# A change to a kernel

A Trainium2 kernel in raw Bass. Each change is traced through the code before it is run; then its result is given, and at the end why.

## The inputs

From the reference program:

~~~python
D_MODEL = 1024
BATCH = 1
SEQ = 256
DEPTH = 2
CHUNK = 64
Q_BLOCK = 128
PLE_DIM = 256
MLA_HEADS = 16
MLA_Q_LORA = D_MODEL // 2
MLA_KV_LORA = D_MODEL // 4
MLA_NOPE = 128
MLA_ROPE = 64
MLA_V = 128
ROPE_THETA = 10000.0
GLA_HEADS = 4
GLA_QK = D_MODEL // 2
GLA_VD = D_MODEL
GLA_DK = GLA_QK // GLA_HEADS
GLA_DV = GLA_VD // GLA_HEADS
GLA_GATE_RANK = 16
GLA_TAU = 16.0
D_FF = 2816
CONV_W = 3
N_MLA = (DEPTH + 1) // 2
N_GLA = DEPTH // 2
DN_ALPHA = (2 * DEPTH) ** 0.25
DN_BETA = (8 * DEPTH) ** -0.25
EPS = 1e-5
NEG_INF = -1e30
N_META = 16
N_A = DEPTH // 2
N_B = DEPTH - N_A
N_HEADS = 8
HEAD_DIM = D_MODEL // N_HEADS
CONV_WIDTH = 3
BLOCK = 128
PAD = (-N_META) % BLOCK
LN_EPS = 1e-5
DEEPNORM_ALPHA = (2 * DEPTH) ** 0.25
DEEPNORM_BETA = (8 * DEPTH) ** -0.25
NEG_INF_2 = -1e30
_drawn_inputs = setup_inputs
def setup_inputs(seed=0):
    out = dict(first_inputs(seed))
    for name, value in second_inputs(seed + 1).items():
        if name != "x":
            out[name + "_2"] = value
    return out
def setup_inputs(seed=0):
    import zlib
    import numpy as np
    out = dict(_drawn_inputs(seed))
    spreads = {}
    factors = {'mla_q_norm': 8.0,
     'mla_kv_norm': 8.0,
     'mla_w_uk': 2.784,
     'gla_b_a': 5.992,
     'gla_o_norm': 33.534,
     'ln1_g': 3.667,
     'ln1_b': 3.928,
     'ln2_g': 3.893,
     'ln2_b': 3.982,
     'ffn_conv_b': 8.0,
     'ple_b_gate': 54.844,
     'f_bias_2': 60.552}
    for name, (base, spread) in spreads.items():
        noise = np.random.default_rng([zlib.crc32(name.encode()), seed]).standard_normal(out[name].shape)
        drawn = base * np.exp(spread * noise) if base else spread * noise
        out[name] = __import__('jax').numpy.asarray(drawn.astype(out[name].dtype))
    for name, factor in factors.items():
        out[name] = (out[name] * factor).astype(out[name].dtype)
    return out
~~~

## The kernel

This version passes the check below. Parts that the changes do not touch are left out, as marked.

~~~python
from contextlib import ExitStack
import numpy as np
import concourse.bass as bass
from concourse import mybir
F32 = mybir.dt.float32
F32R = mybir.dt.float32r
I32 = mybir.dt.int32
ALU = mybir.AluOpType
ACT = mybir.ActivationFunctionType
AX_X = mybir.AxisListType.X
P = 128
D = 1024
KD = D // P
SEQ = 256
META = 16
T = META + SEQ
TOK = slice(META, T)
# ... lines 18 to 21 left out
SLOTS = 7
AHEAD = 4
CHUNK = 64
# ... lines 25 to 33 left out
PHASES = [("mla_in", 7), ("mla_qr", 2), ("mla_qn", 4), ("mla_kn", 2), ("mla_v", 2), ("mla_mid", 10), ("mla_oa", 8), ("mla_ob", 8)]
# ... lines 35 to 49 left out
def mla_source(half, what, i):
    return 7 + 10 * half + MLA_HALF[what] + i
# ... lines 52 to 59 left out
for _i, _s in enumerate(["init", "ln0", "ln1", "ple0", "ln2", "ln3", "ple1", "ln4", "ln5", "ln6", "ln7", "ln8"]):
# ... lines 61 to 73 left out
NPAR = 0
# ... lines 75 to 79 left out
NCON = 0
# ... lines 81 to 83 left out
def token_blocks(cw):
    if cw.start:
        return [(META, P), (META + P, P)]
# ... lines 87 to 93 left out
def ffn_cols(f):
    return slice(0, T) if f in (2, 3) else TOK
def build(nc, stream, xT, metaT, pT, pos, params, consts, causal, wa2, out):
    ctx = ExitStack()
    with ctx:
        def sb(name, shape, dt=F32):
            return ctx.enter_context(nc.sbuf_tensor(name, shape, dt))
        def sem(name):
            return ctx.enter_context(nc.semaphore(name))
        raw_at = -(-nc.sbuf_base // 32) * 32
        raw = sb("raw", [P, SLOTS, UNIT])
        w_hi = sb("w_hi", [P, SLOTS, UNIT], F32R)
        w_lo = nc.alloc_sbuf_tensor_at("w_lo", [P, SLOTS, UNIT], F32R, offset=raw_at)
        x = sb("x", [P, KD, T])
        y = sb("y", [P, KD, T])
        a_hi = sb("a_hi", [P, KD, T], F32R)
        a_lo = sb("a_lo", [P, KD, T], F32R)
# ... lines 111 to 120 left out
        par = sb("par", [P, NPAR])
        con = sb("con", [P, NCON])
# ... lines 123 to 126 left out
        icol = sb("icol", [P, 4], I32)
        ps = ctx.enter_context(nc.psum_tensor("ps", [P, 8, 512], F32))
# ... lines 129 to 135 left out
        ident = con[:, CCOL["ident"]:CCOL["ident"] + P]
        suffix = con[:, CCOL["suffix"]:CCOL["suffix"] + P]
        swap = con[:, CCOL["swap"]:CCOL["swap"] + P]
        chunk_of = con[:, CCOL["chunk_of"]:CCOL["chunk_of"] + 2]
        def pcol(name, i=0):
            return par[:, COL[name] + i:COL[name] + i + 1]
        def ccol(name):
            return con[:, CCOL[name]:CCOL[name] + 1]
# ... lines 144 to 181 left out
        posi = view(tmp, 1664, SEQ).bitcast(I32)
# ... lines 183 to 188 left out
        g_aT = view(tmp, 0, SEQ)
        g_S = view(tmp, 256, 4, 256)
        g_dec = view(tmp, 1280, 4, 4)
        g_bn = view(tmp, 1296, 8, 6)
        g_mv = view(tmp, 1344, 8, 2)
        g_rstd = view(tmp, 1360, 2, 4)
        vT = view(tmp, 0, 2, T)
        mask_a = view(tmp, 544, 416)
        sm_a = view(tmp, 544, 3, 416)
        pt_a = view(tmp, 1792, 2, 384)
        ptm_a = view(tmp, 2560, 2, SEQ)
        row_mean = cols[:, 20:23]
        row_var = cols[:, 24:27]
        row_c = cols[:, 28:32]
        cq_col = view(cols, 44, 2, 8)
        w_landed = [sem(f"w_landed{i}") for i in range(SLOTS)]
# ... lines 205 to 212 stand in the diff
        meta_split = sem("meta_split")
        h_hi_ready = sem("h_hi_ready")
        h_split = sem("h_split")
        act_step = sem("act_step")
        dve_step = sem("dve_step")
        pool_step = sem("pool_step")
        y_ready = sem("y_ready")
        sq_ready = sem("sq_ready")
        sums_ready = sem("sums_ready")
        stats_ready = sem("stats_ready")
        mean_ready = sem("mean_ready")
        rstd_ready = sem("rstd_ready")
        mean_spread = sem("mean_spread")
        rstd_spread = sem("rstd_spread")
        down_tile = sem("down_tile")
        var_ready = sem("var_ready")
# ... lines 229 to 303 left out
        c_ready = sem("c_ready")
        v_zeroed = sem("v_zeroed")
        q_spread = sem("q_spread")
        mask_ready = sem("mask_ready")
        cq_ready = sem("cq_ready")
        cq_copied = sem("cq_copied")
        aq_copied = sem("aq_copied")
        cols_of = {name: slice(0, T) if name in ("ffn2", "conv", "ffn3") else TOK for name in LN}
        pooled_of = {name: 7 if name.startswith("ffn") else 6 for name in LN}
        def each_unit(phase, body, n=None, first=0):
            n = n or dict(PHASES)[phase]
            base = BASE[phase] + first
            for i in range(n):
                body(base + i, (base + i) % BANKS, i, i // 2, i % BANKS)
        block = ctx.enter_context(nc.Block())
        @block.sync
        def _(sp):
# ... lines 321 to 328 stand in the diff
                load(u)
            for n in range(KD):
                sp.wait_ge(x_ready, 9 * (KD - 1) + n + 1)
                sp.dma_start(out[n * P:(n + 1) * P, :], x[:, n, TOK]).then_inc(out_done, 16)
            sp.wait_ge(out_done, 16 * KD)
        @block.scalar
        def _(act):
            def hi(u):
                if u < UNITS:
                    act.wait_ge(w_landed[u % SLOTS], 16 * (u // SLOTS + 1))
                    nc.scalar.activation(w_hi[:, u % SLOTS, :], raw[:, u % SLOTS, :], ACT.Copy).then_inc(w_hi_ready, 1)
            def hi_next(u):
                hi(u + AHEAD)
            steps = [0]
            def link(ins):
                steps[0] += 1
                ins.then_inc(act_step, 1)
# ... lines 346 to 355 left out
            def warm(func):
                spare(func)
            def layer_norm(k, cw, after=None):
                blocks, rows = len(token_blocks(cw)), token_blocks(cw)[0][1]
                act.wait_ge(var_ready, k + 1)
                nc.scalar.activation(row_var[0:rows, 0:blocks], row_var[0:rows, 0:blocks], ACT.Sqrt).then_inc(std_ready, 1)
                if after is not None:
                    hi_next(after)
                for n in range(KD):
# ... lines 365 to 368 left out
                    if k < 9:
                        nc.scalar.activation(a_hi[:, n, cw], y[:, n, cw], ACT.Identity, scale=pcol("ln_g", KD * k + n),
                                             bias=pcol("ln_b", KD * k + n)).then_inc(x_hi_ready, 1)
            def exponentials(a, w0, w1, sm):
                at = 4 * (a % 2)
                act.wait_ge(maxed, a + 1)
                for b, part in ((0, slice(0, w0)), (1, slice(w0, w0 + w1))):
# ... lines 376 to 378 left out
            def ffn(f):
# ... lines 380 to 382 left out
                def up(u, slot, i, j, r):
                    jb = r // 2
                    if conv:
                        act.wait_ge(unit_done, u + 1)
                        tap, done = ((f_tg, gate_tap), (f_tu, up_tap))[r % 2]
                        nc.scalar.activation(tap[:, jb, 0:n_cols], ps[:, slot, 0:n_cols], ACT.Identity,
                                             scale=par[:, bass.ds(COL["conv_w"] + (3 * f + 2) * 2 * NF + i, 1)],
                                             bias=par[:, bass.ds(COL["conv_b"] + f * 2 * NF + i, 1)]).then_inc(done, 1)
# ... lines 391 to 400 left out
                    if r % 2 == 1:
                        act.wait_ge(h_ready, f * NF + j + 1)
                        nc.scalar.activation(h_hi[:, bass.ds(j, 1), cw], f_h[:, jb:jb + 1, 0:n_cols],
                                             ACT.Copy).then_inc(h_hi_ready, 1)
                def down(u, slot, i, j, r):
                    hi_next(u)
                warm(ACT.Gelu_apprx_tanh if conv else ACT.Silu)
                each_unit(f"up{f}", up)
                warm(ACT.Sqrt)
# ... lines 410 to 413 left out
                each_unit(f"down{f}", down, 10)
                squares(k, range(4), cw)
                hi_next(BASE[f"down{f}"] + 10)
                each_unit(f"down{f}", down, 10, 11)
# ... lines 418 to 426 left out
            def projected(l, i):
                u = BASE[f"proj{l}"] + i
                act.wait_ge(unit_done, u + 1)
                for b in range(2):
                    two = pp[:, 4 * i + 2 * b:4 * i + 2 * b + 2, :].rearrange("p a b -> p (a b)")
                    nc.scalar.activation(two, ps[:, 4 + b, :], ACT.Copy).then_inc(pp_copied, 1)
            def embedding(l):
                warm(ACT.Sigmoid)
                u = BASE[f"gate{l}"]
                for n in range(KD):
# ... lines 437 to 440 left out
                    for m in ([n - 1] if 0 < n < KD - 1 else [n - 1, n] if n else []):
                        act.wait_ge(px_ready, KD * l + m + 1)
                        nc.scalar.activation(b_hi[:, m, TOK], x[:, m, TOK], ACT.Copy).then_inc(x_hi_ready, 1)
                    hi_next(u + n)
            def load_p(l):
                act.dma_start(p_raw, pT[l].rearrange("(k p) t -> p k t", p=P)).then_inc(in_p, 16)
            def split_p(l):
                act.wait_ge(in_p, 16 * (l + 1))
                for n in range(2):
                    nc.scalar.activation(b_hi[:, n, TOK], p_raw[:, n, :], ACT.Copy).then_inc(p_hi, 1)
            def plain(phase, k, cw, per=1):
                early = 3 if per == 1 else 0
                for i in range(early):
                    hi_next(BASE[phase] + i)
                last = dict(PHASES)[phase] - 1
                for i in range(last + 1):
                    if early <= i < last or i == last and per > 1:
                        hi_next(BASE[phase] + i)
                    if i == last - 1 and per == 1:
# ... lines 460 to 480 stand in the diff
                if n < 6:
                    nc.scalar.activation(c_raw[:, n, :], ps[:, (u + n) % BANKS, 0:SEQ], ACT.Copy).then_inc(c_copied, 1)
                    nc.scalar.activation(c_sq[:, n, :], ps[:, (u + n) % BANKS, 0:SEQ], ACT.Square).then_inc(c_copied, 1)
                else:
                    nc.scalar.activation(kr_raw, ps[:, (u + n) % BANKS, 0:SEQ], ACT.Copy).then_inc(c_copied, 1)
                if n < 6:
                    hi_next(u + n)
                if n == 2:
                    act.wait_ge(rope_arg, 1)
                    nc.scalar.activation(sinT, sinT, ACT.Sin).then_inc(rope_tab, 1)
                    nc.scalar.activation(cosT, cosT, ACT.Sin).then_inc(rope_tab, 1)
                    warm(ACT.Sqrt)
            act.wait_ge(c_var, 2)
            nc.scalar.activation(row_c, row_c, ACT.Sqrt).then_inc(c_std, 1)
            for n in range(6):
                act.wait_ge(c_normed, n + 1)
                nc.scalar.activation(b_hi[:, n, TOK], c_raw[:, n, :], ACT.Copy).then_inc(c_hi, 1)
            hi_next(u + 6)
            def two_tiles(dst, i, bank):
                return nc.scalar.activation(dst[:, 2 * i:2 * i + 2, :].rearrange("p a b -> p (a b)"), ps[:, bank, :], ACT.Copy)
# ... lines 501 to 510 left out
            def mla_value(u, i, banks):
                act.wait_ge(unit_done, u + 1)
                for m in range(2):
                    nc.scalar.activation(vm[:, m, 512 * i:512 * i + 512], ps[:, banks[m], :], ACT.Copy).then_inc(v_copied, 1)
            warm(ACT.Exp)
# ... lines 516 to 533 left out
            for i in range(18):
# ... lines 535 to 549 left out
                if i < 16:
# ... lines 551 to 553 left out
                    nc.scalar.activation(pt_m[:, i % 2, :], ps[:, 6, 0:384], ACT.Copy).then_inc(turned_sb, 1)
                if 1 <= i <= 16:
                    act.wait_ge(mixed, i)
                    nc.scalar.activation(h_hi[:, i - 1, TOK], ps[:, 7, 0:SEQ], ACT.Copy).then_inc(h_hi_ready, 1)
            warm(ACT.Sqrt)
# ... lines 559 to 566 left out
            act.dma_start(g_wa2[0:32, :], wa2).then_inc(in_wa2, 16)
# ... lines 568 to 576 left out
            for m in range(2):
                nc.scalar.activation(g_k[:, m, :], ps[:, m, :], ACT.Copy).then_inc(gk_copied, 1)
# ... lines 579 to 588 left out
            for m in range(2):
                nc.scalar.activation(g_v[:, m, 0:512], ps[:, 2 + m, :], ACT.Copy).then_inc(gv_copied, 1)
# ... lines 591 to 599 left out
            for m in range(2):
                nc.scalar.activation(g_v[:, m, 512:1024], ps[:, m, :], ACT.Copy).then_inc(gv_copied, 1)
            for i in range(4):
                u = BASE["gla_q"] + i
                act.wait_ge(unit_done, u + 1)
                nc.scalar.activation(g_q[:, i, :], ps[:, (u + 2) % BANKS, 0:SEQ], ACT.Copy, scale=GLA_SCALE).then_inc(gq_copied, 1)
                hi_next(u)
            def gate_r(n):
                act.wait_ge(unit_done, BASE["gla_r"] + n + 1)
                nc.scalar.activation(g_rs[:, n, :], ps[:, n % 2, 0:SEQ],
                                     ACT.Copy if n in (3, 4) else ACT.Silu).then_inc(gr_ready, 1)
# ... lines 611 to 613 left out
            def gla_high(t):
                act.wait_ge(go_h, t + 1)
                nc.scalar.activation(h_hi[:, t, TOK], g_h[:, t, :], ACT.Copy).then_inc(h_hi_ready, 1)
            for n in range(6):
# ... lines 618 to 621 left out
                if n == 2:
                    warm(ACT.Sqrt)
# ... lines 624 to 637 left out
            warm(ACT.Sqrt)
# ... lines 639 to 647 left out
            layer_norm(LN["ffn2"], slice(0, T))
            for i in range(24):
                u, n = BASE["conv_in"] + i, i // 3
                act.wait_ge(unit_done, u + 1)
                if i % 3 == 0:
                    nc.scalar.activation(f_tg[:, n % 2, :], ps[:, u % BANKS, 0:T], ACT.Copy).then_inc(cg_copied, 1)
                hi_next(u)
                if i % 3 == 2:
                    act.wait_ge(hc_ready, n + 1)
                    nc.scalar.activation(h_hi[:, n, :], f_h[:, n % 2, :], ACT.Copy).then_inc(h_hi_ready, 1)
            plain("conv_out", LN["conv"], slice(0, T))
            layer_norm(LN["conv"], slice(0, T))
            ffn(3)
            layer_norm(LN["ffn3"], slice(0, T))
            for n in range(8):
                u = BASE["kv_k"] + n
                act.wait_ge(unit_done, u + 1)
                nc.scalar.activation(k_sh[:, n, :], ps[:, u % BANKS, 0:T], ACT.Copy).then_inc(ks_copied, 1)
                hi_next(u)
            for n in range(8):
# ... lines 668 to 671 left out
                nc.scalar.activation(vT[:, n % 2, :], ps[:, u % BANKS, 0:T], ACT.Copy).then_inc(vT_copied, 1)
# ... lines 673 to 680 left out
            act.dma_start(mask_a, causal).then_inc(in_causal, 16)
            ffn(4)
            layer_norm(LN["ffn4"], TOK)
            warm(ACT.Exp)
            def query(n):
                u = BASE["att_q"] + n
                act.wait_ge(unit_done, u + 1)
                nc.scalar.activation(a_q[:, n, :], ps[:, ATT_Q_BANK[n], 0:SEQ], ACT.Copy, scale=ATT_SCALE).then_inc(aq_copied, 1)
# ... lines 689 to 691 left out
            for i in range(-2, 9):
# ... lines 693 to 699 left out
                if 0 <= i < 8:
# ... lines 701 to 703 left out
                    nc.scalar.activation(pt_a[:, a % 2, :], ps[:, 6 + a % 2, 0:384], ACT.Copy).then_inc(turned_sb, 1)
                    nc.scalar.activation(ptm_a[:, a % 2, :], ps[:, 2 + a % 2, SEQ:512], ACT.Copy).then_inc(turned_sb, 1)
                if 1 <= i:
                    act.wait_ge(mixed, a)
                    nc.scalar.activation(h_hi[:, i - 1, TOK], ps[:, 2 + (a - 1) % 2, 0:SEQ], ACT.Copy).then_inc(h_hi_ready, 1)
            warm(ACT.Sqrt)
# ... lines 710 to 747 left out
        def _(dve):
            def lo(u):
                if u < UNITS:
                    dve.wait_ge(w_hi_ready, u + 1)
                    nc.vector.tensor_tensor(w_lo[:, u % SLOTS, :], raw[:, u % SLOTS, :], w_hi[:, u % SLOTS, :].bitcast(F32),
                                            ALU.subtract).then_inc(w_lo_ready, 1)
            def lo_next(u):
                lo(u + AHEAD)
# ... lines 756 to 763 left out
            def layer_norm(k, cw, split):
                n_cols = cw.stop - cw.start
                blocks, rows = len(token_blocks(cw)), token_blocks(cw)[0][1]
                mean, spread = row_mean[0:rows, 0:blocks], row_var[0:rows, 0:blocks]
                def summed(bank, base):
                    return ps[0:rows, bank, base:base + blocks * P].rearrange("p (b w) -> p b w", w=P)[:, :, 0]
# ... lines 770 to 796 left out
                for n in range(KD):
                    if k < 9:
                        dve.wait_ge(x_hi_ready, X_SPLIT[split] + n + 1)
                        if n == 0:
                            dve.wait_ge(dve_step, made)
                        nc.vector.tensor_tensor(a_lo[:, n, cw], x[:, n, cw], a_hi[:, n, cw].bitcast(F32),
                                                ALU.subtract).then_inc(x_split, 1)
# ... lines 804 to 837 left out
            def ffn(f):
# ... lines 839 to 842 left out
                def taps(t, jb, slot, i, dve_count):
                    w = COL["conv_w"] + 3 * f * 2 * NF
                    nc.vector.scalar_tensor_tensor(t[:, jb, 1:SEQ], ps[:, slot, 0:SEQ - 1],
                                                   par[:, bass.ds(w + 2 * NF + i, 1)], t[:, jb, 1:SEQ],
                                                   ALU.mult, ALU.add).then_inc(tapped, 1)
                    dve.wait_ge(tapped, dve_count)
                    return nc.vector.scalar_tensor_tensor(t[:, jb, 2:SEQ], ps[:, slot, 0:SEQ - 2],
                                                          par[:, bass.ds(w + i, 1)], t[:, jb, 2:SEQ], ALU.mult, ALU.add)
# ... lines 851 to 877 left out
                if f == 4:
                    dve.wait_ge(in_causal, 16)
# ... lines 880 to 889 left out
                def evict(half, n):
                    if n < 3:
                        dve.wait_ge(down_tile, 6 * f + 3 * half + n + 1)
                    else:
                        dve.wait_ge(unit_done, BASE[f"down{f}"] + 11 * half + 11)
                    residual(LN[f"ffn{f}"], 4 * half + n, 4 * (1 - half) + n, cw)
                each_unit(f"down{f}", down, 10)
# ... lines 897 to 900 left out
                if conv:
                    each_unit(f"down{f}", down, 10, 11)
# ... lines 903 to 907 left out
                else:
                    each_unit(f"down{f}", down, 9, 11)
# ... lines 910 to 919 left out
            def embedding(l):
# ... lines 921 to 923 left out
                for n in range(KD):
# ... lines 925 to 929 left out
                    for m in ([n - 1] if 0 < n < KD - 1 else [n - 1, n] if n else []):
                        dve.wait_ge(x_hi_ready, X_SPLIT[f"ple{l}"] + m + 1)
                        nc.vector.tensor_tensor(b_lo[:, m, TOK], x[:, m, TOK], b_hi[:, m, TOK].bitcast(F32),
                                                ALU.subtract).then_inc(x_split, 1)
                lo_next(u + KD - 1)
            def values(n):
                dve.wait_ge(vt_turned, n + 1)
                dve.wait_ge(v_zeroed, 1)
                nc.vector.tensor_copy(v_sh[0:META, 0, n * P:(n + 1) * P], ps[0:META, 4 + n % 2, 0:P]).then_inc(vs_copied, 1)
# ... lines 939 to 945 left out
            def plain(phase, k, cw, per=1):
                n_units = dict(PHASES)[phase]
                early = 3 if per == 1 else 0
                for i in range(early):
                    lo_next(BASE[phase] + i)
                for i in range(n_units):
                    u = BASE[phase] + i
                    if i % per == per - 1:
                        ahead = i >= 5
                        for back in reversed(range(per)):
                            if ahead:
                                lo_next(u - back)
                        dve.wait_ge(unit_done, u + 1)
                        residual(k, i // per, (u - per + 1) % BANKS, cw)
                        for back in reversed(range(per)):
                            if i - back >= early and not ahead:
                                lo_next(u - back)
# ... lines 963 to 971 stand in the diff
            for u in range(1, AHEAD):
                lo(u)
            u = BASE["mla_in"]
            lo_next(u)
            dve.wait_ge(in_con, 16)
            dve.wait_ge(in_pos, 48)
            link(nc.vector.tensor_copy(posf, posi))
            link(nc.vector.tensor_scalar(cosT, posf, ccol("inv_freq"), None, ALU.mult))
            link(nc.vector.tensor_scalar(rope_a, cosT, float(1 / TWO_PI), MAGIC, ALU.mult, ALU.add))
            link(nc.vector.tensor_scalar(rope_a, rope_a, -MAGIC, None, ALU.add))
            for part in (6.28125, 1.93500518798828125e-3, float(TWO_PI - 6.28125 - 1.93500518798828125e-3)):
                link(nc.vector.scalar_tensor_tensor(cosT, rope_a, -part, cosT, ALU.mult, ALU.add))
            link(nc.vector.tensor_scalar(sinT, cosT, 3.1415925, -3.1415925, ALU.min, ALU.max))
            link(nc.vector.tensor_scalar(rope_b, cosT, float(np.pi / 2), float(TWO_PI), ALU.is_gt, ALU.mult))
            link(nc.vector.scalar_tensor_tensor(cosT, cosT, float(np.pi / 2), rope_b, ALU.add, ALU.subtract))
            nc.vector.tensor_scalar(cosT, cosT, 3.1415925, -3.1415925, ALU.min, ALU.max).then_inc(rope_arg, 1)
            lo_next(u + 1)
            link(nc.vector.tensor_scalar(posi, posi, 6, None, ALU.arith_shift_right))
            link(nc.vector.tensor_scalar(icol[:, 2:4], icol[:, 0:2], 6, None, ALU.arith_shift_right))
            nc.vector.tensor_copy(posf, posi)
            link(nc.vector.tensor_copy(cols[:, 40:42], icol[:, 2:4]))
            nc.vector.tensor_scalar(mask_m[:, 0:P], posf[:, 0:P], cols[:, 40:41], NEG, ALU.is_gt, ALU.mult)
            link(nc.vector.tensor_scalar(mask_m[:, P:384], posf, cols[:, 41:42], NEG, ALU.is_gt, ALU.mult))
            lo_next(u + 2)
            dve.wait_ge(rope_tab, 2)
            link(nc.vector.tensor_scalar(sinT, sinT, ccol("rope_sign"), None, ALU.mult))
            dve.wait_ge(meta_split, 1)
            nc.vector.tensor_tensor(b_lo[:, :, 0:META], x[:, :, 0:META], b_hi[:, :, 0:META].bitcast(F32),
                                    ALU.subtract).then_inc(meta_lo, 1)
            for n in range(3, 6):
                lo_next(u + n)
            dve.wait_ge(c_sums, 1)
            c_summed = ps[:, 6, :].rearrange("p (b w) -> p b w", w=P)[:, :, 0]
            nc.vector.tensor_scalar(row_c[:, 0:2], c_summed[:, 0:2], 1.0 / 512, EPS, ALU.mult, ALU.add).then_inc(c_var, 1)
            nc.vector.tensor_scalar(row_c[:, 2:4], c_summed[:, 2:4], 1.0 / 256, EPS, ALU.mult, ALU.add).then_inc(c_var, 1)
# ... lines 1007 to 1012 stand in the diff
                    nc.vector.scalar_tensor_tensor(c_raw[:, n, :], c_raw[:, n, :], g, ps[:, 6, SEQ * (n // 4):SEQ * (n // 4 + 1)],
                                                   ALU.mult, ALU.mult).then_inc(c_normed, 1)
                if n > 0:
                    dve.wait_ge(c_hi, n)
                    nc.vector.tensor_tensor(b_lo[:, n - 1, TOK], c_raw[:, n - 1, :], b_hi[:, n - 1, TOK].bitcast(F32),
                                            ALU.subtract).then_inc(c_split, 1)
            lo_next(BASE["mla_in"] + 6)
            dve.wait_ge(kr_swapped, 1)
            dve.wait_ge(c_copied, 13)
            dve.wait_ge(c_split, 6)
            nc.vector.tensor_tensor(kr_raw, kr_raw, cosT, ALU.mult)
            link(nc.vector.tensor_tensor(qr_t[:, 0, :], ps[:, 7, 0:SEQ], sinT, ALU.mult))
            dve.wait_ge(zeroed, 3)
            nc.vector.tensor_tensor(krm[0:64, 0, :], kr_raw[0:64, :], qr_t[0:64, 0, :], ALU.add).then_inc(kr_ready, 1)
            nc.vector.tensor_tensor(krm[64:P, 1, :], kr_raw[64:P, :], qr_t[64:P, 0, :], ALU.add).then_inc(kr_ready, 1)
            def rope(half, i, bank):
                dve.wait_ge(qr_swapped, 2 * half + i + 1)
# ... lines 1030 to 1126 left out
            def head_gate(m, t):
                dve.wait_ge(go_turned, m + 1)
                dve.wait_ge(gr_ready, R_SILU[t])
                rows = slice(m * P, (m + 1) * P)
                return nc.vector.scalar_tensor_tensor(g_h[:, t, rows], ps[:, (6, 4)[m] + t // 4, (t % 4) * P:(t % 4 + 1) * P],
                                                      pcol("o_norm", t), g_rs[:, t, rows], ALU.mult, ALU.mult)
# ... lines 1133 to 1175 left out
            layer_norm(LN["ffn2"], slice(0, T), "ln4")
# ... lines 1177 to 1195 left out
            plain("conv_out", LN["conv"], slice(0, T))
            layer_norm(LN["conv"], slice(0, T), "ln5")
            ffn(3)
            layer_norm(LN["ffn3"], slice(0, T), "ln6")
# ... lines 1200 to 1248 left out
        def _(pe):
            def three(dst, wh, wl, xh, xl, first, last):
                nc.tensor.matmul(dst, wh, xh, start=first, stop=False, skip_group_check=True)
                nc.tensor.matmul(dst, wh, xl, start=False, stop=False, skip_group_check=True)
                return nc.tensor.matmul(dst, wl, xh, start=False, stop=last, skip_group_check=True)
            def tile(u, t):
                return w_hi[:, u % SLOTS, t * P:(t + 1) * P], w_lo[:, u % SLOTS, t * P:(t + 1) * P]
            def keep_busy(n, bank=5):
                for _ in range(n):
                    nc.tensor.matmul(ps[:, bank, 0:P], ones[:, :], ones[:, :], start=True, stop=True, skip_group_check=True)
            def whole(cw, src_hi, src_lo, shift=0):
                def body(u, slot, i, j, r):
                    pe.wait_ge(w_lo_ready, u + 1)
                    for k in range(KD):
                        ins = three(ps[:, (slot + shift) % BANKS, 0:cw.stop - cw.start], *tile(u, k), src_hi[:, k, cw], src_lo[:, k, cw],
                                    k == 0, k == KD - 1)
                    ins.then_inc(unit_done, 1)
                return body
            def opening(phase, cw, src_hi, src_lo, split, count, n_units):
                base = BASE[phase]
                pe.wait_ge(w_lo_ready, base + n_units)
# ... lines 1270 to 1276 left out
            def stream_product(phase, cw, src_hi, src_lo, x_stage, n_units=3):
                opening(phase, cw, src_hi, src_lo, x_split, X_SPLIT[x_stage], n_units)
                each_unit(phase, whole(cw, src_hi, src_lo), dict(PHASES)[phase] - n_units, n_units)
            def sums(k, cw, pooled):
                blocks = token_blocks(cw)
                rows = blocks[0][1]
                def column(which, src, first=False, last=False):
                    bank, base = ((6, 0), sum_place(cw))[which]
                    for j, (at, _) in enumerate(blocks):
                        ins = nc.tensor.matmul(ps[0:rows, bank, base + j * P:base + (j + 1) * P], src[:, at:at + rows], ones[:, :],
                                               start=first and j == 0, stop=last, skip_group_check=True)
# ... lines 1288 to 1299 left out
            def spread(k, cw, bank, row, ready, done):
                blocks = token_blocks(cw)
                rows = blocks[0][1]
                pe.wait_ge(ready, k + 1)
                for j, (at, _) in enumerate(blocks):
                    ins = nc.tensor.transpose(ps[:, bank, at - cw.start:at - cw.start + rows],
                                              row[0:rows, j:j + 1].to_broadcast([rows, P]), ident[0:rows, 0:rows])
# ... lines 1307 to 1314 left out
            def spread_c(t):
# ... lines 1316 to 1318 left out
                nc.tensor.matmul(ps[:, 4 + t % 4, 0:T], ident[:, t:t + 1].to_broadcast([P, P]), neg_c,
                                 start=True, stop=True, skip_group_check=True).then_inc(q_spread, 1)
            def turn_c():
                pe.wait_ge(mask_ready, 8)
                for b in range(2):
                    ins = nc.tensor.matmul(ps[:, 4, 8 * b:8 * b + 8], cum_c[0:8, META + b * P:META + (b + 1) * P], ident[0:8, 0:8],
                                           start=True, stop=True, skip_group_check=True)
                ins.then_inc(cq_ready, 1)
            def ffn(f, src_hi, src_lo, x_stage):
# ... lines 1328 to 1330 left out
                opening(f"up{f}", cw, src_hi, src_lo, x_split, X_SPLIT[x_stage], 3)
                for i in range(3, 2 * NF):
                    u = BASE[f"up{f}"] + i
                    whole(cw, src_hi, src_lo)(u, u % BANKS, i, i // 2, i % BANKS)
# ... lines 1335 to 1340 left out
                for half in range(2):
                    bank = 4 * (1 - half)
                    def down(u, slot, i, j, r):
                        pe.wait_ge(w_lo_ready, u + 1)
                        if half == 0:
# ... lines 1346 to 1352 left out
                    u = BASE[f"down{f}"] + 11 * half
                    pe.wait_ge(w_lo_ready, u + 1)
                    pe.wait_ge(h_split, base + (2 if half == 0 else NF))
# ... lines 1356 to 1360 left out
                    closing = (1, 2 if f in CONV_FFNS else 3)[half]
                    each_unit(f"down{f}", down, 10 - closing, 11 * half + 1)
                    u += 11 - closing
                    pe.wait_ge(w_lo_ready, u + closing)
# ... lines 1365 to 1375 left out
            def project(l, i, quarters):
                u = BASE[f"proj{l}"] + i
                pe.wait_ge(w_lo_ready, u + 1)
                pe.wait_ge(p_split, 2 * (l + 1))
                if i:
                    pe.wait_ge(pp_copied, 4 * l + 1 + quarters[0] // 2)
                for q in quarters:
                    dst = ps[:, 4 + q // 2, (q % 2) * SEQ:(q % 2 + 1) * SEQ]
                    for k in range(2):
                        ins = three(dst, *tile(u, 2 * q + k), b_hi[:, k, TOK], b_lo[:, k, TOK], k == 0, k == 1)
                if q == 3:
                    ins.then_inc(unit_done, 1)
            def wide(phase, cw, k, h_count):
                opening(phase, cw, h_hi, h_lo, h_split, h_count - KD, 4)
                for i in range(4, 8):
                    u = BASE[phase] + i
                    pe.wait_ge(y_ready, KD * k + i - 3)
                    whole(cw, h_hi, h_lo)(u, u % BANKS, i, i // 2, i % BANKS)
# ... lines 1394 to 1400 stand in the diff
                    ins = nc.tensor.matmul(ps[:, 6, (at + b) * P:(at + b + 1) * P], acc[:, tokens:tokens + P], ones[:, :],
                                           start=True, stop=True, skip_group_check=True)
            ins.then_inc(c_sums, 1)
            pe.wait_ge(c_copied, 13)
            pe.wait_ge(in_con, 16)
            nc.tensor.matmul(ps[:, 7, 0:SEQ], swap, kr_raw, start=True, stop=True).then_inc(kr_swapped, 1)
            keep_busy(2)
            pe.wait_ge(c_rstd, 1)
            for j in range(4):
                ins = nc.tensor.transpose(ps[:, 6, j * P:(j + 1) * P], row_c[:, j:j + 1].to_broadcast([P, P]), ident)
            ins.then_inc(c_spread, 1)
            keep_busy(6)
            def mla_query(u, bank, fresh=False):
                pe.wait_ge(w_lo_ready, u + 1)
                for q in range(2):
                    for k in range(4):
                        if fresh and q == 0:
# ... lines 1418 to 1421 left out
            def mla_swap(half, i, bank):
                pe.wait_ge(qr_copied, 2 * half + i + 1)
                nc.tensor.matmul(ps[:, bank, :], swap, qr_raw[:, 2 * i:2 * i + 2, :].rearrange("p a b -> p (a b)"),
                                 start=True, stop=True).then_inc(qr_swapped, 1)
            def mla_key(u, banks):
                pe.wait_ge(w_lo_ready, u + 1)
# ... lines 1428 to 1432 left out
            def mla_value(u, banks):
                pe.wait_ge(w_lo_ready, u + 1)
                for m in range(2):
                    tokens = slice(META + m * P, META + (m + 1) * P)
                    for k in range(2):
                        w = slice(512 * k, 512 * k + 512)
                        ins = three(ps[:, banks[m], :], b_hi[:, 4 + k, tokens], b_lo[:, 4 + k, tokens],
                                    w_hi[:, u % SLOTS, w], w_lo[:, u % SLOTS, w], k == 0, k == 1)
                ins.then_inc(unit_done, 1)
            def mla_scores(t):
# ... lines 1443 to 1445 left out
                for b, at, width in ((0, 0, P), (1, P, SEQ)):
                    block_q = slice(b * P, (b + 1) * P)
                    dst = ps[:, 4 + t % 2, at:at + width]
                    nc.tensor.matmul(dst, qn[:, slot, block_q], kn[:, slot, 0:width], start=True, stop=False,
                                     skip_group_check=True)
                    ins = nc.tensor.matmul(dst, qr[:, slot // 2, block_q], krm[:, t % 2, 0:width], start=False, stop=True,
                                           skip_group_check=True)
# ... lines 1453 to 1463 left out
            def mla_mix(t):
# ... lines 1465 to 1467 left out
                v = slice((t % 8) * P, (t % 8 + 1) * P)
                nc.tensor.matmul(ps[:, 7, 0:SEQ], vm[:, 0, v], pt_m[:, t % 2, 0:SEQ], start=True, stop=False,
                                 skip_group_check=True)
                nc.tensor.matmul(ps[:, 7, P:SEQ], vm[:, 1, v], pt_m[:, t % 2, SEQ:384], start=False, stop=True,
                                 skip_group_check=True).then_inc(mixed, 1)
            def mla_out(u, part, bank):
                pe.wait_ge(w_lo_ready, u + 1)
# ... lines 1475 to 1583 left out
            ffn(0, a_hi, a_lo, "ln0")
# ... lines 1585 to 1590 left out
            stream_product("gate0", TOK, a_hi, a_lo, "ln1")
            pe.wait_ge(pp_copied, 4)
            opening("gla_a", TOK, b_hi, b_lo, x_split, X_SPLIT["ple0"], 1)
            def by_token(phase, i, first_bank):
                u = BASE[phase] + i
                slot = u % BANKS
                pe.wait_ge(w_lo_ready, u + 1)
                for kk in range(2):
                    k = 2 * (i % 4) + kk
                    for m in range(2):
                        tokens = slice(META + m * P, META + (m + 1) * P)
                        w = slice(512 * kk, 512 * kk + 512)
                        ins = three(ps[:, first_bank + m, :], b_hi[:, k, tokens], b_lo[:, k, tokens],
                                    w_hi[:, u % SLOTS, w], w_lo[:, u % SLOTS, w], k == 0, k == KD - 1)
# ... lines 1605 to 1608 left out
            pe.wait_ge(in_wa2, 16)
# ... lines 1610 to 1618 left out
            for m in range(2):
                for hd in range(4):
                    ins = nc.tensor.matmul(ps[:, 4, hd * 4 + 2 * m:hd * 4 + 2 * m + 2], g_la[:, m, hd * P:(hd + 1) * P],
                                           chunk_of, start=True, stop=True, skip_group_check=True)
# ... lines 1623 to 1626 left out
            def update(c):
                m, rows = c // 2, slice(CHUNK * (c % 2), CHUNK * (c % 2 + 1))
                if c > 0:
                    pe.wait_ge(state_ready, c)
                for hd in range(4):
                    ins = nc.tensor.matmul(ps[:, 4 + hd // 2, (hd % 2) * 256:(hd % 2 + 1) * 256],
                                           g_k[rows, m, hd * P:(hd + 1) * P], g_v[rows, m, hd * 256:(hd + 1) * 256],
                                           start=True, stop=True, skip_group_check=True)
                ins.then_inc(upd_ready, 1)
            def read_state(c):
                m, rows = c // 2, slice(CHUNK * (c % 2), CHUNK * (c % 2 + 1))
                pe.wait_ge(state_ready, c + 1)
                for hd in range(4):
                    ins = nc.tensor.matmul(ps[rows, (6, 2)[m] + hd // 2, (hd % 2) * 256:(hd % 2 + 1) * 256],
                                           g_q[:, hd, CHUNK * c:CHUNK * (c + 1)], g_S[:, hd, :],
                                           start=True, stop=True, skip_group_check=True)
# ... lines 1643 to 1651 left out
            def gate_r(n):
# ... lines 1653 to 1655 left out
                whole(TOK, b_hi, b_lo)(u, n % 2, n, 0, 0)
            pe.wait_ge(gv_copied, 2)
            for i in range(4):
# ... lines 1659 to 1664 left out
                whole(TOK, b_hi, b_lo, 2)(u, u % BANKS, i, i // 2, i)
# ... lines 1666 to 1679 left out
            ffn(1, a_hi, a_lo, "ln2")
# ... lines 1681 to 1686 left out
            stream_product("gate1", TOK, a_hi, a_lo, "ln3")
            pe.wait_ge(meta_lo, 1)
            ffn(2, b_hi, b_lo, "ple1")
            stats(LN["ffn2"], slice(0, T), 7)
            stream_product("conv_in", slice(0, T), a_hi, a_lo, "ln4")
            keep_busy(9)
            wide("conv_out", slice(0, T), LN["conv"], H_SPLIT["ffn3"])
            ffn(3, a_hi, a_lo, "ln5")
            stats(LN["ffn3"], slice(0, T), 7)
            stream_product("kv_k", slice(0, T), a_hi, a_lo, "ln6")
            def turn_values(n):
# ... lines 1698 to 1700 left out
                for at, first, rows in ((0, 0, META), (P, META, P), (2 * P, META + P, P)):
                    ins = nc.tensor.transpose(ps[0:rows, 4 + n % 2, at:at + P], vT[:, n % 2, first:first + rows], ident)
                ins.then_inc(vt_turned, 1)
            for n in range(8):
                u = BASE["kv_v"] + n
                whole(slice(0, T), a_hi, a_lo)(u, u % BANKS, n, n // 2, n % BANKS)
# ... lines 1707 to 1709 left out
            whole(slice(0, T), a_hi, a_lo)(u, u % BANKS, 0, 0, 0)
            turn_values(7)
            pe.wait_ge(vs_copied, 16)
            ffn(4, a_hi, a_lo, "ln6")
            stats(LN["ffn4"], TOK, 7)
            u_q, u_o = BASE["att_q"], BASE["att_o"]
            pe.wait_ge(w_lo_ready, u_q + 3)
            for k in range(KD):
                pe.wait_ge(x_split, X_SPLIT["ln7"] + k + 1)
                for n in range(3):
                    ins = three(ps[:, ATT_Q_BANK[n], 0:SEQ], *tile(u_q + n, k), a_hi[:, k, TOK], a_lo[:, k, TOK], k == 0, k == KD - 1)
                    if k == KD - 1:
                        ins.then_inc(unit_done, 1)
            def att_query(n):
                pe.wait_ge(w_lo_ready, u_q + n + 1)
                pe.wait_ge(aq_copied, {3: 1, 4: 2, 5: 4, 6: 5, 7: 6}[n])
                for k in range(KD):
                    ins = three(ps[:, ATT_Q_BANK[n], 0:SEQ], *tile(u_q + n, k), a_hi[:, k, TOK], a_lo[:, k, TOK], k == 0, k == KD - 1)
                ins.then_inc(unit_done, 1)
            def att_scores(t):
# ... lines 1730 to 1733 left out
                for b, at, width in ((0, 0, META + P), (1, META + P, T)):
                    ins = nc.tensor.matmul(ps[:, 4 + a % 2, at:at + width], a_q[:, t, b * P:(b + 1) * P], k_sh[:, t, 0:width],
                                           start=True, stop=True, skip_group_check=True)
                ins.then_inc(scores, 1)
            def att_turn(t):
# ... lines 1739 to 1746 left out
                for at, src in ((0, p0[:, META:META + P]), (P, p1[:, META:META + P]), (2 * P, p1[:, META + P:T])):
# ... lines 1748 to 1751 left out
            def att_mix(t):
                a = 16 + t
                v = slice(t * P, (t + 1) * P)
                pe.wait_ge(turned_sb, 16 + 2 * (t + 1))
                nc.tensor.matmul(ps[:, 2 + a % 2, 0:SEQ], v_sh[:, 1, v], pt_a[:, a % 2, 0:SEQ], start=True, stop=False,
                                 skip_group_check=True)
                nc.tensor.matmul(ps[:, 2 + a % 2, P:SEQ], v_sh[:, 2, v], pt_a[:, a % 2, SEQ:384], start=False, stop=False,
                                 skip_group_check=True)
                nc.tensor.matmul(ps[:, 2 + a % 2, 0:SEQ], v_sh[:, 0, v], ptm_a[:, a % 2, :], start=False, stop=True,
                                 skip_group_check=True).then_inc(mixed, 1)
            def att_out(t):
                if t == 0:
                    pe.wait_ge(w_lo_ready, u_o + 4)
# ... lines 1765 to 1786 left out
            for n in range(4, 8):
                pe.wait_ge(w_lo_ready, u_o + n + 1)
# ... lines 1789 to 1792 left out
            ffn(5, a_hi, a_lo, "ln8")
# ... lines 1794 to 1804 left out
def _mla_units(i):
# ... lines 1806 to 1810 left out
    for half in (slice(0, 8), slice(8, 16)):
        wide = slice(half.start * P, half.stop * P)
        yield _units(_tiles(uq[:, half, :P].reshape(512, 1024)))
        yield _units(_tiles(uq[:, half, P:].reshape(512, 512)))
# ... lines 1815 to 1869 left out
def _constants():
# ... lines 1871 to 1883 left out
    first = np.where(np.arange(META + P)[None, :] <= META + q, 0.0, NEG)
    second = np.where(np.arange(T)[None, :] <= META + P + q, 0.0, NEG)
    return c, np.concatenate([first, second], axis=1).astype(np.float32)
def kernel(**inputs):
# ... lines 1888 to 1890 left out
    consts, causal = _constants()
# ... lines 1892 to 1894 left out
    arrays = {
        "stream": np.concatenate(list(_stream(i)), axis=0),
        "xT": i["x"][0].T,
        "metaT": i["meta_2"].T,
        "pT": i["p"][:, 0].transpose(0, 2, 1),
        "pos": i["positions"],
        "params": _params(i),
        "consts": consts,
# ... lines 1903 to 1912 left out
~~~

## The check

Each version is built for the chip and then run in the instruction-level simulator with its race detector on. The run must end, and the outputs must be finite and agree with the reference within bounds. A version can fail by a data race, a semaphore race, a deadlock, NaN or inf, wrong values, a read of memory that it has not written, or a refusal by the build. The simulator fills memory that was never written with NaN and refuses most reads of bytes that still belong to an earlier tile.

## Change 1, to the kernel above

~~~diff
--- before.py
+++ after.py
@@ -205,8 +205,8 @@
         w_hi_ready = sem("w_hi_ready")
         w_lo_ready = sem("w_lo_ready")
         unit_done = sem("unit_done")
-        in_x, in_meta, in_pos, in_par, in_con, in_p, in_causal, in_wa2, out_done = (
-            sem(n) for n in ("in_x", "in_meta", "in_pos", "in_par", "in_con", "in_p", "in_causal", "in_wa2", "out_done"))
+        in_x, in_x_end, in_meta, in_pos, in_par, in_con, in_p, in_causal, in_wa2, out_done = (
+            sem(n) for n in ("in_x", "in_x_end", "in_meta", "in_pos", "in_par", "in_con", "in_p", "in_causal", "in_wa2", "out_done"))
         zeroed = sem("zeroed")
         x_hi_ready = sem("x_hi_ready")
         x_split = sem("x_split")
@@ -321,8 +321,23 @@
             def load(u):
                 sp.dma_start(raw[:, u % SLOTS, :], stream[SOURCE[u]:SOURCE[u] + 1, :, :].rearrange("a p n -> p (a n)")
                              ).then_inc(w_landed[u % SLOTS], 16)
-            sp.dma_start(x[:, :, TOK], xT.rearrange("(k p) t -> p k t", p=P)).then_inc(in_x, 16)
-            for u in range(SLOTS):
+            def load_x(half):
+                k = slice(4 * half, 4 * half + 4)
+                rows = slice(4 * half * P, (4 * half + 4) * P)
+                sp.dma_start(x[:, k, TOK], xT[rows, :].rearrange("(k p) t -> p k t", p=P)).then_inc((in_x, in_x_end)[half], 16)
+            load_x(0)
+            load(0)
+            load_x(1)
+            load(1)
+            load(2)
+            sp.dma_start(posi, pos.partition_broadcast(P).rearrange("q a t -> q (a t)")).then_inc(in_pos, 16)
+            sp.dma_start(con[:, :], consts).then_inc(in_con, 16)
+            load(3)
+            for b in range(2):
+                sp.dma_start(icol[:, b:b + 1], pos[0, b * P:(b + 1) * P].rearrange("(p a) -> p a", a=1)).then_inc(in_pos, 16)
+            sp.dma_start(x[:, :, 0:META], metaT.rearrange("(k p) t -> p k t", p=P)).then_inc(in_meta, 16)
+            sp.dma_start(par[:, :], params).then_inc(in_par, 16)
+            for u in range(4, SLOTS):
                 load(u)
             for u in range(SLOTS, UNITS):
                 sp.wait_ge(unit_done, u - SLOTS + 1)
@@ -460,21 +475,20 @@
                         hi_next(BASE[phase] + last)
                     if i % per == per - 1:
                         squares(k, [i // per], cw)
-            act.dma_start(par[:, :], params).then_inc(in_par, 16)
-            act.dma_start(con[:, :], consts).then_inc(in_con, 16)
-            act.dma_start(x[:, :, 0:META], metaT.rearrange("(k p) t -> p k t", p=P)).then_inc(in_meta, 16)
-            act.dma_start(posi, pos.partition_broadcast(P).rearrange("q a t -> q (a t)")).then_inc(in_pos, 16)
-            for b in range(2):
-                act.dma_start(icol[:, b:b + 1], pos[0, b * P:(b + 1) * P].rearrange("(p a) -> p a", a=1)).then_inc(in_pos, 16)
+            act.wait_ge(zeroed, 2)
+            warm(ACT.Copy)
+            act.wait_ge(in_x, 16)
+            for n in range(4):
+                nc.scalar.activation(a_hi[:, n, TOK], x[:, n, TOK], ACT.Copy).then_inc(x_hi_ready, 1)
             hi(0)
-            act.wait_ge(in_x, 16)
-            for n in range(KD):
+            act.wait_ge(in_x_end, 16)
+            for n in range(4, KD):
                 nc.scalar.activation(a_hi[:, n, TOK], x[:, n, TOK], ACT.Copy).then_inc(x_hi_ready, 1)
             for u in range(1, AHEAD):
                 hi(u)
             act.wait_ge(in_meta, 16)
             nc.scalar.activation(b_hi[:, :, 0:META], x[:, :, 0:META], ACT.Copy).then_inc(meta_split, 1)
-            act.wait_ge(zeroed, 2)
+            act.wait_ge(in_par, 16)
             u = BASE["mla_in"]
             for n in range(7):
                 act.wait_ge(unit_done, u + n + 1)
@@ -963,9 +977,9 @@
             nc.vector.memset(ones[:, :], 1.0).then_inc(zeroed, 1)
             nc.vector.memset(ones1[:, :], 1.0).then_inc(zeroed, 1)
             nc.vector.memset(krm.rearrange("p a b -> p (a b)"), 0.0).then_inc(zeroed, 1)
-            lo(0)
-            dve.wait_ge(in_x, 16)
             for n in range(KD):
+                if n == 4:
+                    lo(0)
                 dve.wait_ge(x_hi_ready, n + 1)
                 nc.vector.tensor_tensor(a_lo[:, n, TOK], x[:, n, TOK], a_hi[:, n, TOK].bitcast(F32),
                                         ALU.subtract).then_inc(x_split, 1)
@@ -1007,6 +1021,7 @@
             dve.wait_ge(c_std, 1)
             nc.vector.reciprocal(row_c, row_c).then_inc(c_rstd, 1)
             dve.wait_ge(c_spread, 1)
+            dve.wait_ge(in_par, 16)
             for n in range(7):
                 if n < 6:
                     g = pcol("q_norm", n) if n < 4 else pcol("kv_norm", n - 4)
@@ -1394,7 +1409,19 @@
                 stats(k, cw, 6)
             pe.wait_ge(zeroed, 1)
             keep_busy(20)
-            stream_product("mla_in", TOK, a_hi, a_lo, "init", 1)
+            pe.wait_ge(w_hi_ready, 1)
+            for k in range(KD):
+                pe.wait_ge(x_hi_ready, k + 1)
+                nc.tensor.matmul(ps[:, 0, 0:SEQ], tile(0, k)[0], a_hi[:, k, TOK], start=k == 0, stop=False, skip_group_check=True)
+            for k in range(KD):
+                pe.wait_ge(x_split, k + 1)
+                nc.tensor.matmul(ps[:, 0, 0:SEQ], tile(0, k)[0], a_lo[:, k, TOK], start=False, stop=False, skip_group_check=True)
+            pe.wait_ge(w_lo_ready, 1)
+            for k in range(KD):
+                ins = nc.tensor.matmul(ps[:, 0, 0:SEQ], tile(0, k)[1], a_hi[:, k, TOK], start=False, stop=k == KD - 1,
+                                       skip_group_check=True)
+            ins.then_inc(unit_done, 1)
+            each_unit("mla_in", whole(TOK, a_hi, a_lo), 6, 1)
             for at, acc in ((0, acc1), (2, acc2)):
                 pe.wait_ge(c_pooled, at // 2 + 1)
                 for b, (tokens, _) in enumerate(token_blocks(TOK)):
~~~

### Trace

1. Hunks in order.
- Semaphores: adds `in_x_end`, with ten targets and ten names.
- SP: x arrives as two DMAs (k 0..3 on `in_x`, k 4..7 on `in_x_end`). `posi`, `con`, `icol`, meta x and `par` move to the SP queue, interleaved with `load(0)`..`load(6)`.
- ACT: those six DMAs go. `zeroed >= 2` moves to the front with a new `warm(ACT.Copy)`. x splits around `hi(0)`. A wait `in_par >= 16` comes before the `mla_in` loop.
- DVE: `lo(0)` moves to n == 4, and `in_x` is no longer waited.
- DVE: `in_par >= 16` is added before the normalisation loop.
- PE: unit 0 of `mla_in` is written out as three passes into `ps[:, 0, 0:SEQ]`, then `each_unit("mla_in", whole(...), 6, 1)`.

2. Does the tuple unpack, and does each semaphore reach its value? The names match in order. `in_x`, `in_x_end`, `in_meta`, `in_par` and `in_con` each get one DMA of 16 here and are waited at 16. `in_pos` gets `posi` plus two `icol` loads, 48, waited at 48. The Trainium skill says that only the full count of a DMA semaphore means all data landed, and that DMAs sharing one can fill a partial count. 48 is the full sum of the three, so no subset meets it.

3. Do the loads cover the same bytes? Half 0 takes `xT` rows 0..511 into x[:, 0:4, 16:272]; half 1 takes rows 512..1023 into x[:, 4:8, 16:272]. Each rearranges to 128 x 4 x 256 on both sides. Meta fills columns 0..15, disjoint. Weight loads: 0, then 1, 2, then 3, then `range(4, SLOTS)` = 4, 5, 6; every slot 0..6 once, each with its own `w_landed`. `load(7)` still waits `unit_done >= 1`. Plain copies from SP need neither cast nor accumulation, so they are legal there.

4. Could moving the DMAs off ACT lose an order? Queue order does not order DMA completion, so every reader needs a wait.
- `con` and `posi`: DVE has `dve.wait_ge(in_con, 16)` and `dve.wait_ge(in_pos, 48)` before `tensor_copy(posf, posi)`; PE has its own `in_con` wait before `swap`.
- Meta x: ACT waits `in_meta`; DVE reads after `meta_split >= 1`.
- `par`: the first printed DVE reader is the `g` operand in the normalisation loop, behind the new `in_par` wait. ACT's own readers, such as `ln_g`, come after its new wait.
The early Pool program is among the left-out lines, so nothing is asserted about it.

5. ACT, first trips. `zeroed >= 2` comes from the two DVE memsets, which wait on nothing printed. `warm(ACT.Copy)` calls `spare`, whose body is left out; the moved `zeroed` wait precedes it. Then `in_x >= 16`, copies n = 0..3 (x_hi_ready 1..4), `hi(0)` (`w_landed[0] >= 16`, w_hi_ready 1), `in_x_end >= 16`, copies 4..7 (x_hi_ready 5..8), then hi(1), hi(2), hi(3). Every awaited DMA is issued on SP before its first `unit_done` wait, so none depends on ACT.

6. DVE dropped `in_x`: is x read too early? At n = 0 it waits `x_hi_ready >= 1`, incremented by the ACT copy of x[:, 0], itself after `in_x`. At n = 3 the value 4 is still from half 0. At n = 4 `lo(0)` first waits `w_hi_ready >= 1`, which ACT raises after x_hi_ready 4 and before needing `in_x_end`; then x_hi_ready 5 follows `in_x_end`. At n = 7 it is 8. Only ACT increments this semaphore, in queue order, and the DMA order carries through it.

7. Does `lo(0)` destroy bytes still needed? `w_lo` lies on `raw`, so slot 0 is overwritten in place. Its other reader, `hi(0)`, has completed when w_hi_ready is 1. PE's early passes read `tile(0, k)[0]`, which is `w_hi`, not that memory. The third pass reads `[1]` only after `pe.wait_ge(w_lo_ready, 1)`.

8. PE unit 0. Pass one, k = 0: w_hi_ready 1, x_hi_ready 1, start=True; k = 3 waits 4; k = 7 waits 8. Pass two: x_split 1..8, reading a_lo[:, k] that DVE wrote immediately before that increment. Pass three, k = 0..7: w_lo with a_hi, already awaited in pass one; stop at k = 7, then one `unit_done`. That is 24 matmuls with terms hh, hl, lh, as `three` gives for each k, merely regrouped in the sum. The Trainium skill says a starting matmul clears the written bits of its bank over the quadrants written, and later ones accumulate. Only the first has start=True, all write 128 partitions and the same 256 columns, and `keep_busy(20)` goes to bank 5. The partial sum survives all three passes.

9. Are the indices 0 right? `PHASES` begins with `("mla_in", 7)`, and the old DVE waits `n + 1` for x_hi_ready fix the initial count at 0; ACT's `hi(0)` and `u = BASE["mla_in"]` agree with base 0. The remaining call gives units 1..6 and waits w_lo_ready 2..7. Together with unit 0 that is seven increments, which ACT expects for n = 0..6.

10. Might units 1..6 overwrite an unevicted bank? `whole` carries no eviction wait itself. For u >= 4, `lo(u)` needs `hi(u)`, which ACT issues as `hi_next(u - 4)` after copying unit u - 4. Unit 4 thus follows eviction of unit 0, unit 6 that of unit 2. With BANKS, whose value is not printed, at 4 or more this covers reuse; the chain is unaltered by the diff. PE also holds x_split 8 before these units, so `a_lo` is complete.

11. Is there a cycle? SP issues its opening DMAs without waits. ACT needs DMA and zeroed until `unit_done >= 1`. DVE needs ACT for x_hi 1..4, w_hi 1, x_hi 5..8, in just ACT's order. PE needs x_hi 8, x_split 8, w_lo 1, all available before ACT's `unit_done` wait. The new ACT `in_par` wait sits on a DMA issued before load(4). None closes a loop.

12. Weighing. No fault found in the printed lines. The riskiest new access is PE reading `a_hi` and `w_hi` while ACT and DVE still work on later k; `pe.wait_ge(x_hi_ready, k + 1)` and `pe.wait_ge(w_hi_ready, 1)` close it, with `pe.wait_ge(x_split, k + 1)` for `a_lo`. Residual risk lies in left-out Pool and `spare` lines. The version is expected to pass.

Verdict before the run: it passes the check (chance of passing: 88 in 100).

### Result

The version passed the check. It also gave the right result on a Trainium2 chip.

## Why change 1 passed

A near version failed with a semaphore race:

~~~text
SemaphoreRace: Activation (I-1191) waits for semaphore $110 in_x >= 16, which can be met by SP (I-54) (incremented it to 16) and also by SP (I-56) (incremented it to 32): on hardware the wait may pass after either.
~~~

From that version to this one:

~~~diff
--- before.py
+++ after.py
@@ -206,6 +206,6 @@
         w_lo_ready = sem("w_lo_ready")
         unit_done = sem("unit_done")
-        in_x, in_meta, in_pos, in_par, in_con, in_p, in_causal, in_wa2, out_done = (
-            sem(n) for n in ("in_x", "in_meta", "in_pos", "in_par", "in_con", "in_p", "in_causal", "in_wa2", "out_done"))
+        in_x, in_x_end, in_meta, in_pos, in_par, in_con, in_p, in_causal, in_wa2, out_done = (
+            sem(n) for n in ("in_x", "in_x_end", "in_meta", "in_pos", "in_par", "in_con", "in_p", "in_causal", "in_wa2", "out_done"))
         zeroed = sem("zeroed")
         x_hi_ready = sem("x_hi_ready")
@@ -325,5 +325,5 @@
                 k = slice(4 * half, 4 * half + 4)
                 rows = slice(4 * half * P, (4 * half + 4) * P)
-                sp.dma_start(x[:, k, TOK], xT[rows, :].rearrange("(k p) t -> p k t", p=P)).then_inc(in_x, 16)
+                sp.dma_start(x[:, k, TOK], xT[rows, :].rearrange("(k p) t -> p k t", p=P)).then_inc((in_x, in_x_end)[half], 16)
             load_x(0)
             load(0)
@@ -482,5 +482,5 @@
                 nc.scalar.activation(a_hi[:, n, TOK], x[:, n, TOK], ACT.Copy).then_inc(x_hi_ready, 1)
             hi(0)
-            act.wait_ge(in_x, 32)
+            act.wait_ge(in_x_end, 16)
             for n in range(4, KD):
                 nc.scalar.activation(a_hi[:, n, TOK], x[:, n, TOK], ACT.Copy).then_inc(x_hi_ready, 1)
~~~

The change splits the load of x into two DMAs, and the place where it could most easily have broken is their completion count. In this version `.then_inc((in_x, in_x_end)[half], 16)` gives each half its own semaphore. ACT waits `act.wait_ge(in_x, 16)` before copies 0 to 3 and `act.wait_ge(in_x_end, 16)` before copies 4 to 7, so each wait has one DMA that can meet it.

In the near version both halves incremented `in_x`, and the second wait was `act.wait_ge(in_x, 32)`. The message says that the wait for `in_x >= 16` can be met by SP (I-54), counted to 16, and also by SP (I-56), counted to 32. These are likely the two halves. The first wait therefore did not name half 0.

The Trainium skill's DMA page gives the reason: a transfer runs on up to 16 engines that finish independently, and two transfers in flight on one semaphore can fill a count before the earlier has landed. ACT could then have copied part of x[:, 0:4] before it arrived; this harm on a chip was not run.

DVE no longer waits on `in_x`; `dve.wait_ge(x_hi_ready, n + 1)` carries the order through ACT.

The trace in hindsight. The forecast was right. Steps 2 and 3 decide it: one DMA of 16 on each of `in_x` and `in_x_end`, over disjoint halves of x. Step 2 also stated the rule behind the near version's failure, and recounted 48 for `in_pos` as 16 for `posi` plus twice 16 for `icol`. Step 6 closed the wait that DVE lost.



Step 10 leaned on the value of BANKS, which is not printed, and on ACT's queue order; step 5 left the body of `spare` open, and step 4 the early Pool program. The pass settles these doubts for the simulator, and the right result on the chip agrees for that run.

To carry over. When one load is split into several DMAs that are waited for one by one, check that each part has its own semaphore, or that the later part's increment is ordered after the wait for the earlier part or after the increment which that wait counts; with neither order, a wait for 16 on a shared one can be met by either part, while a single wait for the full sum, as for `in_pos` at 48, is sound.
